# A change to a kernel

A Trainium2 kernel in raw Bass. Each change is traced through the code before it is run; then its result is given, and at the end why.

## The inputs

From the reference program:

~~~python
D_MODEL = 1024
BATCH = 1
SEQ = 1024
DEPTH = 1
DEC_BATCH = 8
DEC_SEQ = 1
PAST_LEN = 2048
PAGE_SIZE = 128
POOL_WIDTH = D_MODEL // 2
POOL_WINDOWS = (2, 4, 8, 16)
POOL_GROUPS = 4
POOL_GROUP_DIM = POOL_WIDTH // POOL_GROUPS
POOL_BUF = 15
N_HEADS = 8
N_KV_HEADS = 4
HEAD_DIM = 64
GROUP = N_HEADS // N_KV_HEADS
ATTN_WIDTH = N_HEADS * HEAD_DIM
KV_WIDTH = N_KV_HEADS * HEAD_DIM
IDX_HEADS = 4
IDX_DIM = 64
TOPK_MAX = 256
Q_BLOCK = 128
N_BUCKETS = 32
MAX_DISTANCE = 128
D_FF = -(-(8 * D_MODEL) // (3 * 256)) * 256
EPS = 1e-6
IN_SPLITS = (POOL_WIDTH, ATTN_WIDTH, KV_WIDTH, KV_WIDTH, IDX_HEADS * IDX_DIM, IDX_DIM, IDX_HEADS, 2 * D_MODEL)
IN_WIDTH = POOL_WIDTH + ATTN_WIDTH + 2 * KV_WIDTH + IDX_HEADS * IDX_DIM + IDX_DIM + IDX_HEADS + 2 * D_MODEL
kernel_name = 'hybrid_pool_dsa_decoder_step'
_drawn_inputs = setup_inputs
def setup_inputs(seed: int = 0) -> dict:
    key = jax.random.key(seed)
    ks = jax.random.split(key, 20)
    n_pages = PAST_LEN // PAGE_SIZE
    n_phys = (DEC_BATCH * n_pages * 5) // 4
    def nrm(k, shape, scale):
        return jax.random.normal(k, shape, jnp.float32) * scale
    perm = jax.random.permutation(ks[0], n_phys)
    page_table = perm[:DEC_BATCH * n_pages].reshape(DEC_BATCH, n_pages).astype(jnp.int32)
    return {
        'x_prompt': nrm(ks[1], (BATCH, SEQ, D_MODEL), 1.0),
        'x_sample': nrm(ks[2], (DEC_BATCH, DEC_SEQ, D_MODEL), 1.0),
        'cache_k': nrm(ks[3], (DEPTH, n_phys, PAGE_SIZE, N_KV_HEADS, HEAD_DIM), 1.0),
        'cache_v': nrm(ks[4], (DEPTH, n_phys, PAGE_SIZE, N_KV_HEADS, HEAD_DIM), 1.0),
        'cache_idx_k': nrm(ks[5], (DEPTH, n_phys, PAGE_SIZE, IDX_DIM), 1.0),
        'state_pool': nrm(ks[6], (DEPTH, DEC_BATCH, POOL_BUF, POOL_WIDTH), 1.0),
        'page_table': page_table,
        'ln1': 1.0 + nrm(ks[7], (DEPTH, D_MODEL), 0.05),
        'w_in': nrm(ks[8], (DEPTH, D_MODEL, IN_WIDTH), D_MODEL ** -0.5),
        'pool_w': nrm(ks[9], (DEPTH, POOL_GROUPS, POOL_GROUP_DIM, POOL_GROUP_DIM), POOL_GROUP_DIM ** -0.5),
        'pool_scale': 1.0 + nrm(ks[10], (DEPTH, POOL_WIDTH), 0.1),
        'w_pool_proj': nrm(ks[11], (DEPTH, POOL_WIDTH, D_MODEL), POOL_WIDTH ** -0.5),
        'w_attn_proj': nrm(ks[12], (DEPTH, ATTN_WIDTH, D_MODEL), ATTN_WIDTH ** -0.5),
        'w_out': nrm(ks[13], (DEPTH, D_MODEL, D_MODEL), D_MODEL ** -0.5),
        'ln2': 1.0 + nrm(ks[14], (DEPTH, D_MODEL), 0.05),
        'w_gate_up': nrm(ks[15], (DEPTH, D_MODEL, 2 * D_FF), D_MODEL ** -0.5),
        'w_down': nrm(ks[16], (DEPTH, D_FF, D_MODEL), D_FF ** -0.5),
        'rel_bias': nrm(ks[17], (N_BUCKETS, N_HEADS), 0.5),
        'ln_final': 1.0 + nrm(ks[18], (D_MODEL,), 0.05),
    }
def setup_inputs(seed=0):
    import zlib
    import numpy as np
    out = dict(_drawn_inputs(seed))
    spreads = {}
    factors = {}
    for name, (base, spread) in spreads.items():
        noise = np.random.default_rng([zlib.crc32(name.encode()), seed]).standard_normal(out[name].shape)
        drawn = base * np.exp(spread * noise) if base else spread * noise
        out[name] = __import__('jax').numpy.asarray(drawn.astype(out[name].dtype))
    for name, factor in factors.items():
        out[name] = (out[name] * factor).astype(out[name].dtype)
    return out
~~~

## The kernel

This version passes the check below. Parts that the changes do not touch are left out, as marked.

~~~python
import math
from contextlib import ExitStack
import concourse.bass as bass
from concourse import mybir
F32 = mybir.dt.float32
F32R = mybir.dt.float32r
I32 = mybir.dt.int32
ALU = mybir.AluOpType
ACT = mybir.ActivationFunctionType
AX = mybir.AxisListType
P = 128
D = 1024
SEQ = 1024
NB = 8
TOK = SEQ + NB
KD = D // P
NCH = 3
CH = TOK // NCH
# ... lines 19 to 60 left out
def decoder_layer(nc, x_prompt, x_sample, cache_k, cache_v, cache_idx_k, state_pool, page_table, ln1, w_in,
# ... lines 62 to 81 left out
    def product(out, w_cols, x_cols, nk):
        for k in range(nk):
            for j, (w, x) in enumerate((("hi", "hi"), ("hi", "lo"), ("lo", "hi"))):
                last = nc.tensor.matmul(out, w_cols(w, k), x_cols(x, k), start=(k == 0 and j == 0), stop=(k == nk - 1 and j == 2))
        return last
    with ExitStack() as outer:
        def sb_in(ctx, name, shape, dt=F32):
            return ctx.enter_context(nc.sbuf_tensor(name, shape, dt))
        def sem_in(ctx, name):
            return ctx.enter_context(nc.semaphore(name))
        ps = outer.enter_context(nc.psum_tensor("banks", [P, 8, 512], F32))
        def sb_at(ctx, name, shape, dt=F32):
            at = -(-nc.sbuf_base // 32) * 32
            return sb_in(ctx, name, shape, dt), at
        def place(name, start, shape, dt, area):
            return nc.alloc_sbuf_tensor_at(name, [P] + shape, dt, offset=area + 4 * start)
# ... lines 98 to 106 left out
        def chunk(c):
            return slice(c * CH, (c + 1) * CH)
        def f32(ap):
            return ap.bitcast(F32)
        split_hi = sem_in(outer, "split_hi"); split_lo = sem_in(outer, "split_lo")
        slab_hi = sem_in(outer, "slab_hi"); slab_lo = sem_in(outer, "slab_lo")
        slab_in = [sem_in(outer, f"slab_in{b}") for b in range(2)]; apw_in = [sem_in(outer, f"apw_in{b}") for b in range(2)]
# ... lines 114 to 118 left out
        qT, qT_at = sb_at(middle, "qT", [P, 4, TOK])
        with ExitStack() as ctx:
            def sb(name, shape, dt=F32):
                return sb_in(ctx, name, shape, dt)
            def sem(name):
                return sem_in(ctx, name)
# ... lines 125 to 144 left out
            ap_w = place("ap_w", 2 * D, [2, 4, P], F32, SC_at)
# ... lines 146 to 320 left out
            def _(sp):
# ... lines 322 to 362 left out
                for i in range(2):
                    sp.dma_start(slab_raw[:, i].rearrange("p (k n) -> p k n", k=KD), w_in_t[:, :, C_G + D + i * P:C_G + D + (i + 1) * P]).then_inc(slab_in[i], 16)
                for m in range(2):
                    for f in range(2):
                        for g in range(2):
                            for e in range(2):
                                sp.dma_start(ap_w[f * HD:(f + 1) * HD, m, 2 * g + e, :],
                                             wap_t[f, g, :, e, m * P:(m + 1) * P]).then_inc(apw_in[m], 16)
# ... lines 371 to 376 left out
            def _(pe):
                mm, tr = nc.tensor.matmul, nc.tensor.transpose
# ... lines 379 to 431 left out
                def spread_sample_queries():
# ... lines 433 to 437 left out
                    mm(ps[0:64, 1, 0:NB], zw[:, :], ident[0:NB, 0:NB], start=True, stop=True).then_inc(zi_ready, 1)
# ... lines 439 to 477 left out
                def join_sample_heads():
# ... lines 479 to 483 left out
                    mm(ps[:, 7, 0:1], wselx[:, :], rsn[:, :], start=True, stop=True).then_inc(ssc_ready, 1)
# ... lines 485 to 516 left out
                for g in range(NG):
                    for c in range(NCH):
# ... lines 519 to 521 left out
                        mm(ps[:, n % 4, 0:CH], poolw[:, g, :], Dp[:, g, c * CH:(c + 1) * CH], start=True, stop=True).then_inc(ap_ready, 1)
                pe.wait_ge(ap_evac, NG * NCH)
                def sum_sample_ties():
# ... lines 525 to 527 left out
                    mm(ps[:, 6, 256:256 + P + 1], before16[:, :], seq[:, 0:P + 1], start=True, stop=True).then_inc(sm_made, 1)
                def sum_lanes():
                    pe.wait_ge(sm_step, STEP["gone"])
                    mm(ps[:, 6, 400:401], before16[:, :], gone[:, P - 1:P], start=True, stop=True).then_inc(sm_made, 1)
                def turn_ranks():
                    pe.wait_ge(sm_step, STEP["ranked"])
                    tr(ps[:, 6, 0:P], rank, ident[:, :])
                    mm(ps[:, 6, P:P + NB], near_rank.rearrange("p x r -> p (x r)"), fold16[:, :], start=True, stop=True).then_inc(sm_made, 1)
# ... lines 536 to 631 left out
                def logits(n):
                    i, g, e = pair(n)
                    x = chunks_before(n)
                    for at, w in key_chunks(i):
                        if x >= 2:
                            pe.wait_ge(min_step, mins_through(x - 2))
                        for f in range(2):
                            half = slice(f * HD, (f + 1) * HD)
                            last = mm(ps[:, 2 * (x % 2) + f, 0:w], qT[half, 2 * g + e, tile_cols(i)], kT[half, g, at:at + w],
# ... lines 641 to 654 left out
                def times_values(n):
# ... lines 656 to 660 left out
                    for j in range(i + 1):
                        for f in range(2):
                            last = mm(ps[f * HD:(f + 1) * HD, 6, t * P:(t + 1) * P], vN[:, j, (2 * g + f) * HD:(2 * g + f + 1) * HD],
                                      probsT[n % 2][:, f, j * P:(j + 1) * P], start=j == 0, stop=j == i, tile_position=(0, f * HD))
                    last.then_inc(pv_done, 1)
                def transpose_sums(i):
# ... lines 667 to 669 left out
                    for t in range(4):
                        for f in range(2):
                            last = mm(ps[f * HD:(f + 1) * HD, 7, t * P:(t + 1) * P], ri[:, 2 * t + f:2 * t + f + 1].to_broadcast([P, HD]),
# ... lines 673 to 686 left out
            def _(pool):
# ... lines 688 to 691 left out
                gp.affine_select(out=ident[:, :], in_=ident[:, :], compare_op=ALU.not_equal, fill=1.0, base=0,
                                 pattern=[[-1, P]], channel_multiplier=1).then_inc(consts_made, 1)
                gp.iota(sub_i[:, :], [[0, 1]], base=0, channel_multiplier=1)
# ... lines 695 to 707 left out
                for i in range(FIRST_TOPK):
                    d = scs[i][:, i * P:(i + 1) * P]
                    gp.affine_select(out=d, in_=d, compare_op=ALU.is_ge, fill=NEG, base=0, pattern=[[-1, P]],
# ... lines 711 to 713 left out
                for b in range(NBUCKETS):
                    end = starts[b + 1] if b + 1 < NBUCKETS else 256
                    gp.tensor_scalar(R[:, 256 - end:256 - starts[b]], rb[:, b:b + 1].to_broadcast([P, end - starts[b]]),
                                     rb[:, NBUCKETS - 1:NBUCKETS], None, ALU.subtract).then_inc(bias_row, 1)
# ... lines 718 to 729 left out
                def hide_later_keys(i):
                    pool.wait_ge(score_step, IH * (i - FIRST_TOPK + 1))
                    d = scs[i][:, i * P:(i + 1) * P]
                    gp.affine_select(out=d, in_=d, compare_op=ALU.is_ge, fill=NONCAUSAL, base=0, pattern=[[-1, P]],
# ... lines 734 to 748 left out
                gp.affine_select(out=before16[:, :], in_=same16[:, :, :].rearrange("p b r -> p (b r)"), compare_op=ALU.is_ge, fill=0.0, base=-1,
# ... lines 750 to 752 left out
                gp.iota(iota_i[:, 0:TOPK], [[1, 16], [16, 16]], base=0, channel_multiplier=0).then_inc(lanes_made, 1)
# ... lines 754 to 758 left out
                gp.iota(iota_i[:, 0:P], [[1, P]], base=0, channel_multiplier=0).then_inc(lanes_made, 1)
# ... lines 760 to 768 left out
                did(gp.tensor_copy(sx[:, :, :, POOLBUF], U[:, :, 16 + SEQ:16 + TOK]))
                for g in range(NG):
                    w = 2 << g
                    src, lag, b = U[:, g, :], 1, 0
                    while lag < w:
                        lo = 2 * lag - 1
                        if step[0] > 1:
                            pool.wait_ge(mix_step, step[0])
                        did(gp.tensor_tensor(pool_tmp[:, b, lo:16 + SEQ], src[:, lo:16 + SEQ], src[:, lo - lag:16 + SEQ - lag], ALU.add))
# ... lines 778 to 782 left out
                    part, lo = w // 2, 16 - w
                    while part:
                        pool.wait_ge(mix_step, step[0])
                        did(gp.tensor_tensor(sx[:, g, :, lo:lo + part], sx[:, g, :, lo:lo + part], sx[:, g, :, lo + part:lo + 2 * part], ALU.add))
                        part //= 2
                    pool.wait_ge(mix_step, step[0])
                    did(gp.tensor_scalar(sd[:, :], sx[:, g, :, lo], 1.0 / w, None, ALU.mult))
                    did(gp.tensor_tensor(Dp[:, g, 0:SEQ], Dp[:, g, 0:SEQ], U[:, g, 16:16 + SEQ], ALU.subtract))
                    pool.wait_ge(mix_step, step[0])
                    gp.tensor_tensor(Dp[:, g, SEQ:TOK], sd[:, :], U[:, g, 16 + SEQ:16 + TOK], ALU.subtract).then_inc(pooled, 1)
# ... lines 793 to 796 left out
                def low_x(u):
                    c, k = units[u]
                    pool.wait_ge(split_hi, u + 1)
                    gp.tensor_tensor(XL[:, k, chunk(c)], hT[:, k, chunk(c)], f32(x_hi[u % 2]), ALU.subtract).then_inc(split_lo, 1)
# ... lines 801 to 811 left out
                def low_slab(m):
                    pool.wait_ge(slab_hi, m + 1)
                    gp.tensor_tensor(gL[m % 2][:, :], raw[:, m % 2, :], f32(gH[m % 2][:, :]), ALU.subtract).then_inc(slab_lo, 1)
                low_slab(0)
                low_slab(1)
                for m in range(KD):
                    for c in range(NCH):
                        pool.wait_ge(g_evac, 3 * m + c + 1)
                        gp.tensor_tensor(M[:, m, chunk(c)], M[:, m, chunk(c)], gbuf[:, m % 2, c, :], ALU.mult).then_inc(merged, 1)
# ... lines 821 to 837 left out
            def _(act):
# ... lines 839 to 847 left out
                def stats(t):
# ... lines 849 to 852 left out
                    A(SC[0:r, D:2 * D], x_ring[0:r, t % 3, :], ACT.Square, accum_out=stat[0:r, 0, t:t + 1]).then_inc(x_squared, 1)
                    act.wait_ge(x_squared, t + 1)
                    A(stat[0:r, 1, t:t + 1], stat[0:r, 0, t:t + 1], ACT.Sqrt, bias=eps[0:r, :], scale=1.0 / D).then_inc(x_root, 1)
                def natural_out(t):
# ... lines 857 to 861 left out
                    A(kst[0:r, b, 0:256], ps[0:r, 4 + b, 0:256], ACT.Copy)
                    A(vN[0:r, t, :], ps[0:r, 4 + b, 256:512], ACT.Copy)
                    A(kst[0:r, b, 256:512], ps[0:r, 6 + b, 0:256], ACT.Copy)
                    A(kst[0:r, b, 512:640].rearrange("p (f d) -> p f d", f=2),
                      ps[0:r, 6 + b, 256:320].unsqueeze(1).to_broadcast([r, 2, HD]), ACT.Copy)
                    A(wiN[0:r, t, :], ps[0:r, 6 + b, 320:324], ACT.Copy, scale=IH ** -0.5 * HD ** -0.5).then_inc(nat_evac, 1)
# ... lines 868 to 890 left out
                def copy_sample_queries():
                    act.wait_ge(nat_evac, NT)
                    A(qid, kst[0:NB, 0, 256:512].rearrange("p (h d) -> p h d", h=IH).unsqueeze(2).to_broadcast([NB, IH, 2, HD]),
                      ACT.Copy).then_inc(qid_ready, 1)
                def copy_spread_queries():
                    act.wait_ge(zi_ready, 2)
                    for f in range(2):
                        half = slice(f * HD, (f + 1) * HD)
                        A(ZI[half, 32 * f:32 * f + NB * (64 + IH)]
                          .rearrange("p (b c) -> p b c", b=NB)[:, :, 0:IH],
                          ps[half, 0, 0:32].rearrange("p (h b) -> p b h", h=IH), ACT.Copy)
                    A(wselx[:, :].rearrange("k (b r) -> k b r", r=16)[:, :, 15], ps[0:32, 1, 0:NB], ACT.Copy)
                    A(wsel[:, :], ps[0:64, 1, 0:NB], ACT.Copy).then_inc(zi_copied, 1)
                def copy_sample_keys(b):
# ... lines 905 to 911 left out
                    A(kidT[:, b % 2, :], flat(0), ACT.Copy).then_inc(kidT_evac, 1)
# ... lines 913 to 924 left out
                def u_out(x):
                    g, c = divmod(x, NCH)
                    act.wait_ge(uq_ready, x + 1)
                    A(U[:, g, 16 + c * CH:16 + (c + 1) * CH], ps[:, x % 6, 0:CH], ACT.Copy).then_inc(uq_evac, 1)
                act.wait_ge(ssc_ready, 1)
                for f in range(2):
                    last = A(SP1[:, :].rearrange("p (b j f) -> p f j b", b=NB, f=2)[:, f],
                             ps[:, 5 + f, 0:KR // 2 * NB].rearrange("p (j b) -> p j b", b=NB), ACT.Copy)
# ... lines 933 to 938 left out
                A(SS[:, 0:P], ps[:, 4, 0:P], ACT.Copy).then_inc(ss_ready, 1)
                for x in range(2, 3 * U_ITEMS):
                    u_out(x)
                    if x == 5:
                        act.wait_ge(pool_fill, 2)
                        act.wait_ge(sm_made, SM["bias_turned"])
                        for j in range(2):
                            last = A(near_bias[:, j, NH * j:NH * j + NH], ps[:, 7, 0:NH], ACT.Copy)
                        last.then_inc(table_made, 1)
                act.wait_ge(stT_ready, 1)
                A(sx[:, :, :, 0:POOLBUF], ps[:, 6, 0:480].rearrange("p (g b t) -> p g b t", g=NG, b=NB), ACT.Copy).then_inc(stT_evac, 1)
                act.wait_ge(uT_ready, 1)
                A(upo[:, :], ps[0:POOLBUF + NB, 7, :], ACT.Copy).then_inc(uT_evac, 1)
# ... lines 952 to 954 left out
                for x in range(3 * U_ITEMS, 3 * (U_ITEMS + Q_ITEMS)):
                    j, c = divmod(x - 3 * U_ITEMS, NCH)
                    act.wait_ge(uq_ready, x + 1)
                    A(qT[:, j, c * CH:(c + 1) * CH], ps[:, x % 6, 0:CH], ACT.Copy, scale=HD ** -0.5).then_inc(uq_evac, 1)
                act.wait_ge(uq_evac, 24)
                act.wait_ge(lanes_made, 2)
                for g in range(2):
                    for f in range(2):
                        for j in range(2):
                            half = slice(f * HD, (f + 1) * HD)
                            at = 8 * j + 4 * g + 2 * f
                            last = A(ZQ[half, g, :, j, at:at + 2], qT[half, 2 * g:2 * g + 2, SEQ + 4 * j:SEQ + 4 * j + 4].rearrange("p e b -> p b e"), ACT.Copy)
                last.then_inc(zq_ready, 1)
                act.wait_ge(pooled, NG)
                for n in range(NG * NCH):
                    g, c = divmod(n, NCH)
                    act.wait_ge(ap_ready, n + 1)
                    A(aP[:, g, c * CH:(c + 1) * CH], ps[:, n % 4, 0:CH], ACT.Copy, scale=pscl[:, g:g + 1]).then_inc(ap_evac, 1)
                def high_x(u):
# ... lines 974 to 976 left out
                    A(x_hi[u % 2], hT[:, k, chunk(c)], ACT.Copy).then_inc(split_hi, 1)
                def keep_x(u):
                    c, k = units[u]
                    act.wait_ge(split_lo, u + 1)
                    A(XH[:, k, chunk(c)], f32(x_hi[u % 2]), ACT.Copy).then_inc(xh_done, 1)
                def high_slab(m):
# ... lines 983 to 985 left out
                    A(gH[m % 2][:, :], raw[:, m % 2, :], ACT.Copy).then_inc(slab_hi, 1)
                def keys_out(q):
# ... lines 988 to 990 left out
                    A(KT[:, 2 * (q % 4):2 * (q % 4) + 2, :, :].rearrange("p c g n -> p (c g n)"), ps[:, 6, :], ACT.Copy).then_inc(KT_evac, 1)
# ... lines 992 to 994 left out
                def probs_out(q):
# ... lines 996 to 998 left out
                    A(PTs[:, 4 * q:4 * q + 4, :].rearrange("p c (rc n) -> p c rc n", rc=4),
                      ps[:, 6, :].rearrange("p (c rc n) -> p c rc n", c=4, rc=4)[:, :, :, 0:16], ACT.Copy).then_inc(PT_evac, 1)
                def new_prob_out():
                    act.wait_ge(sm_made, SM["new_turned"])
                    A(new_probT.rearrange("b (rc n) -> b rc n", rc=4), ps[0:NB, 7, 384:512].rearrange("b (rc n) -> b rc n", rc=4)[:, :, 0:16],
                      ACT.Copy).then_inc(PT_evac, 1)
                def values_out():
                    act.wait_ge(sm_made, SM["values"])
                    for g in range(2):
                        for f in range(2):
                            half = slice(f * HD, (f + 1) * HD)
                            at = 64 * g + 4 * g + 2 * f
                            A(qT[half, 2 * g:2 * g + 2, SEQ:TOK].rearrange("p e (j rc) -> p e j rc", j=2),
                              ps[half, 7, 64 * g:64 * g + 64].rearrange("p (rc j h) -> p h j rc", rc=4, j=2)[:, 4 * g + 2 * f:4 * g + 2 * f + 2],
                              ACT.Copy).then_inc(vf_evac, 1)
                act.wait_ge(bias_out, 16)
                for x in range(PROJ):
# ... lines 1016 to 1023 left out
                    A(M[:, m, chunk(c)], ps[:, x % 6, 0:CH], ACT.Copy).then_inc(p_evac, 1)
# ... lines 1025 to 1050 left out
                for m in range(KD):
                    for c in range(NCH):
# ... lines 1053 to 1055 left out
                        A(gbuf[:, m % 2, c, :], ps[:, (3 * m + c) % 6, 0:CH], ACT.Sigmoid).then_inc(g_evac, 1)
                    if m + 2 < KD:
                        high_slab(m + 2)
                for n in range(PAIRS):
# ... lines 1060 to 1066 left out
                    for f in range(2):
                        for q in range(PTB[i]):
# ... lines 1069 to 1075 left out
                            A(probsT[n % 2][:, f, q * 512:q * 512 + w], ps[:, 4, 0:w], ACT.Copy).then_inc(pt_evac_a, 1)
                    if n and n % 4 == 0:
# ... lines 1078 to 1080 left out
                        A(rinvT, ps[:, 7, :], ACT.Copy).then_inc(rT_evac, 1)
                act.wait_ge(rT_ready, NBLK)
                act.wait_ge(o_evac, NBLK - 1)
                A(rinvT, ps[:, 7, :], ACT.Copy).then_inc(rT_evac, 1)
            @block.vector
            def _(dve):
# ... lines 1087 to 1115 left out
                V.tensor_scalar(last_lane[:, :], last_lane[:, :], 1.0, -NONCAUSAL, ALU.subtract, ALU.mult).then_inc(setup_step, 1)
# ... lines 1117 to 1192 left out
                def pair_round(cols, blocks, r):
                    for c, i in enumerate(blocks):
# ... lines 1195 to 1213 left out
                for r, bit in enumerate(range(BITS - 1, -1, -1)):
# ... lines 1215 to 1248 left out
                sample_step(V.tensor_tensor(srank[:, :], scum[:, 0:P + 1], srank[:, :], ALU.subtract))
# ... lines 1250 to 1257 left out
                sample_step(V.scalar_tensor_tensor(rank, place_in, lane_from, gone, ALU.add, ALU.subtract))
# ... lines 1259 to 1275 left out
                sample_step(V.tensor_tensor(rank_a, ps[:, 6, 0:P], rank_c, ALU.subtract))
# ... lines 1277 to 1290 left out
                for k, i in enumerate((2, 3, 4, 5)):
# ... lines 1292 to 1307 left out
                def late_splits():
                    dve.wait_ge(p_ready, PROJ)
                    for u in range(12, 24):
                        c, k = units[u]
                        dve.wait_ge(split_hi, u + 1)
                        V.tensor_tensor(XL[:, k, chunk(c)], hT[:, k, chunk(c)], f32(x_hi[u % 2]), ALU.subtract).then_inc(split_lo, 1)
# ... lines 1314 to 1359 left out
                def out_block(i):
                    dve.wait_ge(pv_done, 4 * (i + 1))
                    dve.wait_ge(rT_evac, i + 1)
                    V.tensor_tensor(qT[:, :, tile_cols(i)], ps[:, 6, :].rearrange("p (t n) -> p t n", t=4),
# ... lines 1364 to 1384 left out
                out_block(NBLK - 1)
        with ExitStack() as ctx:
            def sem(name):
                return sem_in(ctx, name)
            F2 = 2 * CH
            NYO = 4
            _, base = sb_at(ctx, "tail_area", [P, 23976])
            at_slab, at_g, at_s, at_r = 0, 2 * D, 11 * D + 16, 15720
            x_area = hT_at
            at_half = at_g + 5 * D + 16
            assert base == SC_at
            resid = place("resid", at_r, [KD, TOK], F32, base)
            raw = slab_raw
            sH, sL = place("sH", at_half, [2, D], F32R, base), place("sL", at_half + 2 * D, [2, D], F32R, base)
            S_ = {"hi": sH, "lo": sL}
            x_nat = place("x_nat", at_g + D, [2, D], F32, base)
            gates = place("gates", at_g + 3 * D, [NCH, CH], F32, base)
            gated = place("gated", at_g + 3 * D + NCH * CH, [NCH, CH], F32, base)
            hnH = place("hnH", 0, [KD, TOK], F32R, Z_at)
            hnL_lo = place("hnL_lo", 0, [4, TOK], F32R, qT_at)
            hnL_hi = place("hnL_hi", at_g, [4, TOK], F32R, base)
            def hn(x, k, cols):
                if x == "hi":
                    return hnH[:, k, cols]
                return (hnL_lo if k < 4 else hnL_hi)[:, k % 4, cols]
            rinv = [place(f"rinv{c}", start, [CH], F32, base)[:, :] for c, start in enumerate((at_g + 4 * TOK, at_g + 4 * TOK + CH, at_s + 4 * D))]
            sq = rinv[2]
            ones = place("ones", at_g + 4 * TOK + 2 * CH, [P], F32, base)[:, :]
            PARTS = ((0, 0), (1, 0), (0, 1), (1, 1), "down")
            w_raw, wH, wL = {}, {}, {}
            for name, of, dt, starts in (("w_raw", w_raw, F32, ((base, at_s), (base, at_s + D), (x_area, 6 * D), (x_area, 7 * D), (x_area, 0))),
                                         ("wH", wH, F32R, ((base, at_slab), (base, at_slab + D), (x_area, 8 * D), (x_area, 9 * D), (x_area, 2 * D))),
                                         ("wL", wL, F32R, ((base, at_s + 2 * D), (base, at_s + 3 * D), (x_area, 10 * D), (x_area, 11 * D), (x_area, 4 * D)))):
                for a, (area, start) in enumerate(starts):
                    of[PARTS[a]] = place(f"{name}{a}", start, [2 * D if a == 4 else D], dt, area)[:, :]
            W_ = {"hi": wH, "lo": wL}
            aH, aL = place("aH", 12 * D, [2, TOK], F32R, x_area), place("aL", 12 * D + 2 * TOK, [2, TOK], F32R, x_area)
            A_ = {"hi": aH, "lo": aL}
            sg, ha = place("sg", at_half, [2, CH], F32, base), place("ha", at_half + F2, [2, CH], F32, base)
            yo = place("yo", 6 * D, [NYO, D], F32, x_area)
            junk, lnf = place("junk", 10 * D, [D], F32, x_area)[:, :], place("lnf", 11 * D, [D], F32, x_area)[:, :]
            fst = sb_in(ctx, "fst", [P, 3, NT])
            xn_in = [sem(f"xn_in{b}") for b in range(2)]
            gate2_ready = sem("gate2_ready"); gate_done = sem("gate_done"); proj_ready = sem("proj_ready"); gated_done = sem("gated_done"); merge_done = sem("merge_done")
            xt_ready = sem("xt_ready"); xt_done = sem("xt_done"); out_ready = sem("out_ready"); res_done = sem("res_done")
            hn_hi = sem("hn_hi"); hn_lo = sem("hn_lo"); sq_done = sem("sq_done"); acc_done = sem("acc_done"); acc_copied = sem("acc_copied")
            ssq_ready = sem("ssq_ready"); root_done = sem("root_done"); rinv_done = sem("rinv_done");
            w_in_s = [sem(f"w_in{a}") for a in range(5)]; w_hi = sem("w_hi"); w_lo = sem("w_lo")
            gate_ready = sem("gate_ready"); up_ready = sem("up_ready"); g_scaled = sem("g_scaled"); u_scaled = sem("u_scaled"); silu_done = sem("silu_done")
            act_done = sem("act_done"); act_hi = sem("act_hi"); act_lo = sem("act_lo"); down_ready = sem("down_ready"); y_done = sem("y_done")
# ... lines 1435 to 1439 left out
            NP = len(PARTS)
# ... lines 1441 to 1445 left out
            def chunks_of(t):
                return ((tile_cols(t).stop - 1) // CH) + 1
            def transpose_after(m):
                return (0, 1) if m == 0 else (m + 1, NBLK) if m == KD - 2 else (m + 1,) if m < KD - 1 else ()
            block = ctx.enter_context(nc.Block())
            @block.sync
            def _(sp):
                def slab(i):
# ... lines 1454 to 1456 left out
                    src = w_in_t[:, :, C_G + D + m * P:C_G + D + (m + 1) * P] if i < KD else wo_t[:, :, m * P:(m + 1) * P]
                    sp.dma_start(raw[:, i % 2].rearrange("p (k n) -> p k n", k=KD), src).then_inc(slab_in[i % 2], 16)
                def x_tile(t):
                    if t >= 2:
                        sp.wait_ge(xt_ready, t - 1)
                    sp.dma_start(x_nat[0:rows(t), t % 2, :], xp[tile_cols(t), :] if t < NBLK else xs).then_inc(xn_in[t % 2], 16)
                x_tile(0)
                x_tile(1)
                for m in range(KD):
                    if m >= 2:
                        sp.wait_ge(proj_ready, 3 * (m - 1))
                        for f in range(2):
                            for g in range(2):
                                for e in range(2):
                                    sp.dma_start(ap_w[f * HD:(f + 1) * HD, m % 2, 2 * g + e, :],
                                                 wap_t[f, g, :, e, m * P:(m + 1) * P]).then_inc(apw_in[m % 2], 16)
                    for t in transpose_after(m - 1) if m else ():
                        if t >= 2:
                            x_tile(t)
                    slab(m + 2)
                def load_part(a, g_f, g_d):
                    p = PARTS[a]
                    if p == "down":
                        sp.dma_start(w_raw[p].rearrange("p (k n) -> p k n", k=2), wd_t[:, g_d, :]).then_inc(w_in_s[a], 16)
                    else:
                        sp.dma_start(w_raw[p].rearrange("p (k n) -> p k n", k=KD), wgu_t[:, :, g_f[a]]).then_inc(w_in_s[a], 16)
                first = [slice(j * DFF + f * P, j * DFF + (f + 1) * P) for f in range(2) for j in range(2)]
                for a in range(2):
                    load_part(a, first, slice(0, 2))
                for i in range(KD + 2, 2 * KD):
                    slab(i)
                sp.wait_ge(out_ready, KD * NCH)
                for a in range(2, NP):
                    load_part(a, first, slice(0, 2))
# ... lines 1491 to 1497 left out
                sp.dma_start(lnf, bass.AP(ln_final.tensor, 0, [[0, P], [1, D]])).then_inc(lnf_in, 16)
# ... lines 1499 to 1505 left out
            def _(pe):
                mm, tr = nc.tensor.matmul, nc.tensor.transpose
                def transpose_x(t):
# ... lines 1509 to 1511 left out
                        pe.wait_ge(xt_done, t)
                    for k in range(KD):
                        last = tr(ps[:, 6 + k // 4, k % 4 * P:k % 4 * P + r], x_nat[0:r, t % 2, k * P:(k + 1) * P], ident[0:r, 0:r])
                    last.then_inc(xt_ready, 1)
                def project(m):
                    s = m % 2
                    pe.wait_ge(apw_in[s], 128 * (m // 2 + 1))
                    for c in range(NCH):
                        if m:
                            pe.wait_ge(gated_done, NCH * (m - 1) + c + 1)
                        for k in range(4):
                            last = mm(ps[:, 3 + c, 0:CH], ap_w[:, s, k, :], qT[:, k, chunk(c)], start=k == 0, stop=k == 3)
                        last.then_inc(proj_ready, 1)
                def gate(m):
                    s = m % 2
                    pe.wait_ge(slab_lo, KD + m + 1)
                    for c in range(NCH):
                        if m:
                            pe.wait_ge(gate_done, NCH * (m - 1) + c + 1)
                        product(ps[:, c, 0:CH], lambda w, k: S_[w][:, s, k * P:(k + 1) * P],
                                lambda x, k: X_[x][:, k, chunk(c)], KD).then_inc(gate2_ready, 1)
# ... lines 1533 to 1541 left out
                for m in range(KD):
                    s = m % 2
                    pe.wait_ge(slab_lo, 2 * KD + m + 1)
                    for c in range(NCH):
# ... lines 1546 to 1550 left out
                        product(ps[:, n % 4, 0:CH], lambda w, k: S_[w][:, s, k * P:(k + 1) * P],
                                lambda x, k: X_[x][:, k, chunk(c)], KD).then_inc(out_ready, 1)
                def sum_squares(c):
                    pe.wait_ge(acc_copied, c + 1)
                    mm(ps[:, 5 + c, 0:CH], ones, rinv[c], start=True, stop=True).then_inc(ssq_ready, 1)
                def gates_and_ups(g, first):
                    for f in range(2):
                        for c in range(NCH):
                            n = NCH * f + c
                            for a in range(2):
# ... lines 1561 to 1568 left out
                                product(ps[:, 2 * (n % 2) + a, 0:CH],
                                        lambda w, k: W_[w][(a, f)][:, k * P:(k + 1) * P],
                                        lambda x, k: hn(x, k, chunk(c)), KD).then_inc((gate_ready, up_ready)[a], 1)
# ... lines 1572 to 1576 left out
                def downs(g, first, between):
                    pe.wait_ge(w_lo, g * NP + NP)
                    for c in range(NCH):
                        pe.wait_ge(act_lo, g * CPP + (NCH + c + 1))
                        for m in range(KD):
# ... lines 1582 to 1586 left out
                            product(ps[:, 4 + n % 4, 0:CH], lambda w, k: W_[w]["down"][:, k * D + m * P:k * D + (m + 1) * P],
                                    lambda x, k: A_[x][:, k, chunk(c)], 2).then_inc(down_ready, 1)
# ... lines 1589 to 1600 left out
                def finished_tiles(c, m):
                    for t, at in enumerate(((1, 3), (1, 4), (2, 3), (2, 4), (2, 6))):
# ... lines 1603 to 1615 left out
            def _(pool):
                gp = nc.gpsimd
                for i in range(2 * KD):
                    pool.wait_ge(slab_hi, KD + i + 1)
                    gp.tensor_tensor(sL[:, i % 2, :], raw[:, i % 2, :], f32(sH[:, i % 2, :]), ALU.subtract).then_inc(slab_lo, 1)
                def low_weights(g, parts):
                    for a in parts:
                        p = PARTS[a]
                        pool.wait_ge(w_hi, g * NP + (a + 1))
                        gp.tensor_tensor(wL[p], w_raw[p], f32(wH[p]), ALU.subtract).then_inc(w_lo, 1)
                def low_activations(g, ns):
                    for n in ns:
                        f, c = divmod(n, NCH)
                        pool.wait_ge(act_hi, g * CPP + (n + 1))
                        gp.tensor_tensor(aL[:, f, chunk(c)], ha[:, n % 2, :], f32(aH[:, f, chunk(c)]), ALU.subtract).then_inc(act_lo, 1)
# ... lines 1631 to 1640 left out
            def _(act):
                A = nc.scalar.activation
                def high_slab(i):
# ... lines 1644 to 1648 left out
                    A(sH[:, i % 2, :], raw[:, i % 2, :], ACT.Copy).then_inc(slab_hi, 1)
                def x_out(t):
                    act.wait_ge(xt_ready, t + 1)
                    A(resid[:, :, tile_cols(t)], ps[:, 6:8, :].rearrange("p b (k n) -> p (b k) n", k=4)[:, :, 0:rows(t)], ACT.Copy).then_inc(xt_done, 1)
                def high_merged(c, k):
                    A(XH[:, k, chunk(c)], M[:, k, chunk(c)], ACT.Copy).then_inc(split_hi, 1)
                high_slab(0)
                high_slab(1)
                for m in range(KD):
                    for c in range(NCH):
                        act.wait_ge(gate2_ready, NCH * m + c + 1)
                        if m:
                            act.wait_ge(gated_done, NCH * (m - 1) + c + 1)
                        A(gates[:, c, :], ps[:, c, 0:CH], ACT.Sigmoid).then_inc(gate_done, 1)
                        if m == KD - 1:
                            act.wait_ge(merge_done, NCH * (KD - 2) + c + 1)
# ... lines 1665 to 1672 left out
                def high_weights(g, parts):
                    for a in parts:
                        act.wait_ge(w_in_s[a], g * 16 + 16)
                        A(wH[PARTS[a]], w_raw[PARTS[a]], ACT.Copy).then_inc(w_hi, 1)
                for m in range(KD):
                    for c in range(NCH):
                        n = NCH * m + c
                        act.wait_ge(res_done, n + 1)
                        A(hnH[:, m, chunk(c)], resid[:, m, chunk(c)], ACT.Copy, scale=ln2c[:, m:m + 1]).then_inc(hn_hi, 1)
                        if n > NCH:
                            act.wait_ge(acc_done, n - NCH)
                        A(ps[:, 5 + c, 0:CH] if m == 0 else sq, resid[:, m, chunk(c)], ACT.Square).then_inc(sq_done, 1)
# ... lines 1685 to 1689 left out
                for c in range(NCH):
                    act.wait_ge(acc_done, NCH * (KD - 2) + c + 1)
                    A(rinv[c], ps[:, 5 + c, 0:CH], ACT.Copy).then_inc(acc_copied, 1)
                for c in range(NCH):
                    act.wait_ge(ssq_ready, c + 1)
                    A(rinv[c], ps[:, 5 + c, 0:CH], ACT.Sqrt, bias=eps[:, :], scale=1.0 / D).then_inc(root_done, 1)
                def activations(g, ns):
                    for n in ns:
# ... lines 1698 to 1701 left out
                        A(aH[:, f, chunk(c)], ha[:, n % 2, :], ACT.Copy).then_inc(act_hi, 1)
# ... lines 1703 to 1716 left out
                for t in range(NT):
# ... lines 1718 to 1724 left out
                    A(fst[0:r, 1, t:t + 1], fst[0:r, 0, t:t + 1], ACT.Sqrt, bias=eps[0:r, :], scale=1.0 / D).then_inc(root_done, 1)
            @block.vector
            def _(dve):
                V = nc.vector
                def merge(m, c):
                    dve.wait_ge(proj_ready, NCH * m + c + 1)
# ... lines 1731 to 1733 left out
                    V.tensor_tensor(gated[:, c, :], ps[:, 3 + c, 0:CH], gates[:, c, :], ALU.mult).then_inc(gated_done, 1)
                    dve.wait_ge(gated_done, NCH * m + c + 1)
                    V.tensor_tensor(M[:, m, chunk(c)], M[:, m, chunk(c)], gated[:, c, :], ALU.add).then_inc(merge_done, 1)
                def low_merged(c, k):
                    dve.wait_ge(split_hi, KD * NCH + ((KD - 1) * c + k + 1 if k < KD - 1 else (KD - 1) * NCH + c + 1))
                    V.tensor_tensor(XL[:, k, chunk(c)], M[:, k, chunk(c)], f32(XH[:, k, chunk(c)]), ALU.subtract).then_inc(split_lo, 1)
                for m in range(KD - 1):
                    for c in range(NCH):
                        merge(m, c)
                for k in range(KD - 1):
                    low_merged(0, k)
                merge(KD - 1, 0)
                low_merged(0, KD - 1)
# ... lines 1747 to 1751 left out
                def residual(n):
# ... lines 1753 to 1756 left out
                    V.tensor_tensor(resid[:, m, chunk(c)], resid[:, m, chunk(c)], ps[:, n % 4, 0:CH], ALU.add).then_inc(res_done, 1)
                def low_normed(n):
                    m, c = divmod(n, NCH)
                    dve.wait_ge(hn_hi, n + 1)
                    V.scalar_tensor_tensor(hn("lo", m, chunk(c)), resid[:, m, chunk(c)], ln2c[:, m:m + 1], f32(hnH[:, m, chunk(c)]),
                                           ALU.mult, ALU.subtract).then_inc(hn_lo, 1)
                    if m:
                        dve.wait_ge(sq_done, n + 1)
                        V.tensor_tensor(ps[:, 5 + c, 0:CH], ps[:, 5 + c, 0:CH], sq, ALU.add).then_inc(acc_done, 1)
# ... lines 1766 to 1774 left out
                def activations(g):
                    for n in range(CPP):
# ... lines 1777 to 1780 left out
                        V.tensor_tensor(sg[:, n % 2, :], ps[:, 2 * (n % 2), 0:CH], rinv[c], ALU.mult).then_inc(g_scaled, 1)
# ... lines 1782 to 1784 left out
                        V.tensor_tensor(ha[:, n % 2, :], ps[:, 2 * (n % 2) + 1, 0:CH], rinv[c], ALU.mult).then_inc(u_scaled, 1)
# ... lines 1786 to 1788 left out
                def add_downs(g, c, ms):
                    for m in ms:
                        n = KD * c + m
                        dve.wait_ge(down_ready, g * YPP + (n + 1))
                        V.tensor_tensor(resid[:, m, chunk(c)], resid[:, m, chunk(c)], ps[:, 4 + n % 4, 0:CH], ALU.add).then_inc(y_done, 1)
# ... lines 1794 to 1824 left out
        "pool_scale", "w_pool_proj", "w_attn_proj", "w_out", "ln2", "w_gate_up", "w_down", "rel_bias", "ln_final"]
_OUTS = [(1, SEQ, D), (NB, 1, D), (1, 1, SEQ, NKV, HD), (1, 1, SEQ, NKV, HD), (1, 1, SEQ, HD), (1, 1, POOLBUF, PW),
         (1, NB, 1, NKV, HD), (1, NB, 1, NKV, HD), (1, NB, 1, HD), (1, NB, POOLBUF, PW)]
def kernel(**inputs):
    import numpy as _np
    import concourse.bacc as _bacc
    from concourse.bass_utils import run_bass_kernel_spmd as _run
    nc = _bacc.Bacc("TRN2", target_bir_lowering=False, num_devices=1)
    arrays, args = {}, []
    for name in _INS:
        a = _np.ascontiguousarray(inputs[name])
        arrays[f"in_{name}_dram"] = a
        args.append(nc.dram_tensor(f"in_{name}_dram", a.shape, mybir.dt.from_np(a.dtype), kind="ExternalInput").ap())
    for i, shape in enumerate(_OUTS):
        args.append(nc.dram_tensor(f"out_{i}_dram", shape, F32, kind="ExternalOutput").ap())
# ... lines 1840 to 1842 left out
~~~

## The check

Each version is built for the chip and then run in the instruction-level simulator with its race detector on. The run must end, and the outputs must be finite and agree with the reference within bounds. A version can fail by a data race, a semaphore race, a deadlock, NaN or inf, wrong values, a read of memory that it has not written, or a refusal by the build. The simulator fills memory that was never written with NaN and refuses most reads of bytes that still belong to an earlier tile.

## Change 1, to the kernel above

~~~diff
--- before.py
+++ after.py
@@ -1417,7 +1417,10 @@
                                          ("wL", wL, F32R, ((base, at_s + 2 * D), (base, at_s + 3 * D), (x_area, 10 * D), (x_area, 11 * D), (x_area, 4 * D)))):
                 for a, (area, start) in enumerate(starts):
                     of[PARTS[a]] = place(f"{name}{a}", start, [2 * D if a == 4 else D], dt, area)[:, :]
-            W_ = {"hi": wH, "lo": wL}
+            wQ = {}
+            for a, (area, start) in enumerate(((base, at_s), (base, at_s + D), (x_area, 6 * D), (x_area, 7 * D), (x_area, 0))):
+                wQ[PARTS[a]] = place(f"wQ{a}", start, [2 * D if a == 4 else D], F32R, area)[:, :]
+            W_ = {"hi": wQ, "lo": wL}
             aH, aL = place("aH", 12 * D, [2, TOK], F32R, x_area), place("aL", 12 * D + 2 * TOK, [2, TOK], F32R, x_area)
             A_ = {"hi": aH, "lo": aL}
             sg, ha = place("sg", at_half, [2, CH], F32, base), place("ha", at_half + F2, [2, CH], F32, base)
~~~

### Trace

1. The single hunk adds five F32R tensors `wQ0` to `wQ4` at (base, at_s), (base, at_s + D), (x_area, 6 * D), (x_area, 7 * D) and (x_area, 0), of D, D, D, D and 2 * D words. It also changes `W_` so that "hi" selects `wQ` instead of `wH`. No semaphore, wait, bank or loop changes.

2. Is there enough space? The starts match the `w_raw` row exactly, word for word, so `wQ` is an alias and adds no bytes. Shapes equal those of `wH`, so `W_[w][(a, f)][:, k * P:(k + 1) * P]` stays in range up to 8 * 128 = 1024, and "down" reaches column 2048. Bounds close.

3. Who writes the bytes that PE now reads? Nothing writes under the name `wQ`. The bytes come from `sp.dma_start(w_raw[p]...)`, raised on `w_in_s[a]` by 16. ACT waits `act.wait_ge(w_in_s[a], g * 16 + 16)`, copies to `wH` and raises `w_hi`. Pool waits `w_hi`, computes `wL` and raises `w_lo`. PE waits on `w_lo`: `downs` prints `pe.wait_ge(w_lo, g * NP + NP)`, which is 5 for g = 0 and 10 for g = 1. The chain DMA, ACT, Pool, PE covers the first landing, so the first read finds written bytes.

4. What are the values? `wH` was the copy rounded by `A(wH[...], w_raw[...], ACT.Copy)` and `wL` was raw minus that. PE now takes raw bits typed F32R. If PE rounds on reading as ACT does, the hi factor is unchanged; if it keeps more bits, the low part is counted twice, a small error. The Trainium skill does not say which, nor whether the build insists on a rounded producer. This remains open.

5. Who overwrites the raw bytes next? D_FF is 2816, so with 256 columns per group there are 11 groups, g = 0 to 10. Each reloads the same five `w_raw` places, since `load_part` has a single buffer per part. Before the change the printed readers of `w_raw` were ACT's copy and Pool's subtraction. Once `w_lo` reaches g * NP + a + 1, raw part a is dead and can be refilled while PE multiplies from `wH` and `wL`.

6. Run g = 0. Part 0: DMA to at_s, ACT raises `w_hi` to 1, Pool raises `w_lo` to 1. Part 1 takes `w_lo` to 2. PE then starts `gates_and_ups(0)` with f = 0 and c = 0, 1, 2, reading at_s through `wQ` for 3 chunks of 24 matmuls for each of gate and up, one third of them with the low weights. The refill of part 0 for g = 1 needs only `w_lo` at 1 to protect the old readers. PE's reads come after that same increment, so such a wait cannot cover them.

7. Does a printed wait hold the refill behind PE? The waits for g >= 1 fall in the left-out lines 1491 to 1497. `load_part` itself has none, and the hunk adds none. The separate wH buffers make a gate on PE unnecessary for the old code, and prefetch is the evident use of a raw buffer beside hi and lo copies. A wait on `gate_ready` or `down_ready` could exist there, but it is not visible.

8. Middle trip, g = 5, down part: `w_lo` reaches 30 and `downs(5)` begins reading x_area 0 to 2D over 3 * 8 = 24 products. A load of g = 6's "down" gated on 30 would write those words meanwhile. At g = 10 no refill follows, but `yo` at x_area 6 * D to 10 * D overlaps `wQ2` and `wQ3`. Final output tiles begin in the last `downs`, after the gate and up products, so this overlap is ordered.

9. Could queue order help? DMA issued from SP and matmuls on PE are separate streams; only a semaphore orders them, as the Trainium skill's architecture overview states. ACT's own wait before rewriting `wH` protects `wH` and does not reach the DMA, which precedes it.

10. Weighing: bounds and first write are sound. Rounding is a lesser doubt, as is a build rule on F32R producers. The strongest fault is the weight refill for g = 1 against PE's reads of g = 0 through `wQ`, likely unordered because the raw buffer's release follows Pool's subtraction. The gate lines being unseen leaves some doubt; a data race is the forecast.

Verdict before the run: it fails with a data race (chance of passing: 10 in 100).

### Result

The version read memory that it had not written, or went out of bounds.

~~~text
RuntimeError: Attempt to read data for sbuf tensor wQ0_6252 (id: 99) accessed memory that's potentially conflicting with
  - w_raw0_6237 (line 97, 
~~~

## Why change 1 failed

Another version passed the same check. Against the failing version (the hunks that bear on the fault; 9 others are left out):

~~~diff
--- before.py
+++ after.py
@@ -1417,10 +1422,7 @@
                                          ("wL", wL, F32R, ((base, at_s + 2 * D), (base, at_s + 3 * D), (x_area, 10 * D), (x_area, 11 * D), (x_area, 4 * D)))):
                 for a, (area, start) in enumerate(starts):
                     of[PARTS[a]] = place(f"{name}{a}", start, [2 * D if a == 4 else D], dt, area)[:, :]
-            wQ = {}
-            for a, (area, start) in enumerate(((base, at_s), (base, at_s + D), (x_area, 6 * D), (x_area, 7 * D), (x_area, 0))):
-                wQ[PARTS[a]] = place(f"wQ{a}", start, [2 * D if a == 4 else D], F32R, area)[:, :]
-            W_ = {"hi": wQ, "lo": wL}
+            W_ = {"hi": wH, "lo": wL}
             aH, aL = place("aH", 12 * D, [2, TOK], F32R, x_area), place("aL", 12 * D + 2 * TOK, [2, TOK], F32R, x_area)
             A_ = {"hi": aH, "lo": aL}
             sg, ha = place("sg", at_half, [2, CH], F32, base), place("ha", at_half + F2, [2, CH], F32, base)
~~~

The message blames a read through `wQ0` of bytes that belong to `w_raw0`. The added `place(f"wQ{a}", start, ..., F32R, area)` allocates new tensors at the starts of the `w_raw` row: both index 0 entries sit at (base, at_s) with D words. The last printed writer of those bytes before that read is `sp.dma_start(w_raw[p]...)`. ACT and Pool then write `wH` and `wL`, so nothing writes under a `wQ` name. `product` in `gates_and_ups` for the first group takes `W_["hi"][(0, 0)]`, now `wQ0`, and its read is refused. This is likely the first such matmul; the message prints no instruction. The deciding rule comes from the stated check and the message: the simulator refuses most reads of bytes that still belong to another tensor. Waits do not change ownership.

The printed hunk of the repair deletes `wQ` and restores `W_ = {"hi": wH, "lo": wL}`. PE then reads the tensor ACT wrote. That cures the fault, since no read goes through a name that nothing wrote; it also restores the copied high part and keeps PE off the raw buffer.

On a chip the name means nothing and the first landing's bytes would be present. Whether refills would overtake PE, and how PE treats uncopied fp32 bits, is not settled by the printed lines or the Trainium skill. Harm is unclear and not run.

The trace in hindsight. Step 3 went wrong. It stated "Nothing writes under the name `wQ`" and then concluded that "the first read finds written bytes". It assumed that physical bytes and a semaphore chain satisfy the checker, although the check refuses most reads of bytes still belonging to an earlier tile. The `place` calls, which allocate separate tensors, and `sp.dma_start(w_raw[p]...)` showed the mismatch. `f32(ap)` shows the contrast: it bitcasts the same tensor. Step 2 called `wQ` an alias and did not ask about ownership.

Step 10 repeated "first write are sound" and ranked a refill race, dependent on unseen gates, above a refusal certain at the first group. That race was not shown by any run; the passing version lacks its PE readers of `w_raw`. Step 6 puts both gate and up reads at at_s, but up with f = 0 reads at_s + D through `wQ1`. Step 9 asserts an ACT wait protecting `wH`; printed `high_weights` shows only the `w_in_s` wait. For the same reason step 7 had no ground to say that the separate `wH` buffers make a gate on PE unnecessary for the old code: ACT rewrites `wH` for the next group, and the order against PE's reads must come from lines left out, possibly from a gate on the refill itself.

To carry over. When a change reads existing bytes through a newly placed tensor at the same address, check that something writes them under that new name before the first read. A semaphore chain through the old name does not satisfy this simulator.
